# Hand-over of the four ada_raw slots from the adaLN prologue (units shared by TensorE and VectorE) to the half loads of the first FFN

A Trainium2 kernel in raw Bass, reviewed for correctness before it was run.

## The reference

~~~python
import math
import jax, jax.numpy as jnp
from jax import lax
import numpy as np
D_MODEL = 2048
BATCH = 1
SEQ = 256
DEPTH = 1
GRID_W = 64
CTX_LEN = 256
D_FF = 5632
N_MOD = 9
EPS = 1e-6
HG_WIDTH = D_MODEL // 2
HG_HEADS = 8
HG_DK = HG_WIDTH // HG_HEADS
HG_DV = HG_WIDTH // HG_HEADS
CHUNK = 64
HY_WIDTH = D_MODEL - HG_WIDTH
FILT_EMB = 33
FILT_ORDER = 64
DECAY_TARGET = 1e-2
DECAY_FAST_PCT = 0.3
DECAY_SLOW_PCT = 1.5
COL_Q = 3 * HG_WIDTH
COL_G = 4 * HG_WIDTH
COL_HY = 5 * HG_WIDTH
IN_COLS = 5 * HG_WIDTH + 3 * HY_WIDTH
kernel_name = 'hybrid_hgrn2_hyena_macaron_dit'
F32 = jnp.float32
def _rmsnorm(x, g):
    xf = x.astype(F32)
    y = xf * lax.rsqrt(jnp.mean(xf * xf, axis=-1, keepdims=True) + EPS)
    return (y * g.astype(F32)).astype(x.dtype)
def _modulate(h, shift, scale):
    return h * (1 + scale) + shift
def _swiglu(h, w1, w3, w2):
    return (jax.nn.silu(h @ w1) * (h @ w3)) @ w2
def _flip(a):
    return jnp.flip(a, axis=1)
def _heads(a):
    return a.reshape(a.shape[:-1] + (HG_HEADS, a.shape[-1] // HG_HEADS))
def _hgrn_gates(a, lb):
    a = a.astype(F32)
    logf = jnp.log(lb + (1 - lb) * jax.nn.sigmoid(a))
    k = (1 - lb) * jax.nn.sigmoid(-a)
    return _heads(k), _heads(logf)
def _hgrn_inputs(p, lb):
    k_f, g_f = _hgrn_gates(p[..., :HG_WIDTH], lb[0])
    k_b, g_b = _hgrn_gates(p[..., HG_WIDTH:2 * HG_WIDTH], lb[1])
    v = _heads(p[..., 2 * HG_WIDTH:COL_Q].astype(F32))
    return k_f, g_f, k_b, g_b, v
def _query(p):
    return _heads(p[..., COL_Q:COL_G].astype(F32)) * (HG_DK ** -0.5)
def _hgrn_scan(q, k, v, logf, s0):
    bsz, n, h, _ = q.shape
    dv = v.shape[-1]
    nc = n // CHUNK
    def to_chunks(a):
        return a.reshape(bsz, nc, CHUNK, h, a.shape[-1]).transpose(1, 0, 3, 2, 4)
    lower_tri = jnp.tril(jnp.ones((CHUNK, CHUNK), dtype=bool))[:, :, None]
    def step(s, inp):
        qc, kc, vc, gc = inp
        b = jnp.cumsum(gc, axis=2)
        o = jnp.einsum('bhtk,bhkv->bhtv', qc * jnp.exp(b), s)
        rel = jnp.exp(jnp.where(lower_tri, b[:, :, :, None, :] - b[:, :, None, :, :], -jnp.inf))
        scores = jnp.einsum('bhtk,bhtsk,bhsk->bhts', qc, rel, kc)
        o = o + jnp.einsum('bhts,bhsv->bhtv', scores, vc)
        b_end = b[:, :, -1:, :]
        s = jnp.exp(b_end[:, :, 0, :, None]) * s + jnp.einsum('bhsk,bhsv->bhkv', kc * jnp.exp(b_end - b), vc)
        return s, o
    s_fin, o = lax.scan(step, s0, (to_chunks(q), to_chunks(k), to_chunks(v), to_chunks(logf)))
    o = o.transpose(1, 0, 3, 2, 4).reshape(bsz, n, h, dv)
    return o, s_fin
def _final_state(k, v, logf):
    cum = jnp.cumsum(logf, axis=1)
    return jnp.einsum('blhk,blhv->bhkv', k * jnp.exp(cum[:, -1:] - cum), v)
def _bidir_hgrn(q, k_f, g_f, k_b, g_b, v, s_f, s_b):
    o_f, s_f = _hgrn_scan(q, k_f, v, g_f, s_f)
    o_b, s_b = _hgrn_scan(_flip(q), _flip(k_b), _flip(v), _flip(g_b), s_b)
    return o_f + _flip(o_b), s_f, s_b
def _hgrn_readout(o, g, gain):
    o = o * lax.rsqrt(jnp.mean(o * o, axis=-1, keepdims=True) + EPS) * gain.astype(F32).reshape(HG_HEADS, HG_DV)
    o = o.reshape(o.shape[:2] + (HG_WIDTH,))
    return (o * jax.nn.silu(g.astype(F32))).astype(g.dtype)
def _short_conv(u, w, b, on_grid):
    shape = u.shape
    if on_grid:
        rows = shape[1] // GRID_W
        u = u.reshape(shape[0], rows, GRID_W, shape[2])
    pad = [(0, 0)] * (u.ndim - 2) + [(1, 1), (0, 0)]
    up = jnp.pad(u, pad)
    y = up[..., :-2, :] * w[0] + up[..., 1:-1, :] * w[1] + up[..., 2:, :] * w[2] + b
    return y.reshape(shape)
def _hyena_spectrum(n, w1, b1, w2, b2, w3, b3, freq, w_out):
    w1, b1, w2, b2, w3, b3, freq, w_out = [a.astype(F32) for a in (w1, b1, w2, b2, w3, b3, freq, w_out)]
    pos = jnp.arange(n, dtype=F32)
    t = pos / max(n - 1, 1)
    bands = (FILT_EMB - 1) // 2
    fb = jnp.linspace(1e-4, bands - 1, bands, dtype=F32)
    ang = (2 * math.pi / n) * pos[:, None] * fb[None, :]
    z = jnp.concatenate([t[:, None], jnp.cos(ang), -jnp.sin(ang)], axis=-1)
    hid = jnp.sin(freq * (z @ w1 + b1))
    hid = jnp.sin(freq * (hid @ w2 + b2))
    hid = jnp.sin(freq * (hid @ w3 + b3))
    h = (hid @ w_out).reshape(n, 2, 2, HY_WIDTH)
    deltas = jnp.abs(jnp.linspace(math.log(DECAY_TARGET) / DECAY_SLOW_PCT,
                                  math.log(DECAY_TARGET) / DECAY_FAST_PCT, HY_WIDTH, dtype=F32))
    h = h * jnp.exp(-t[:, None] * deltas)[:, None, None, :]
    h_fwd = h[:, :, 0]
    h_bwd = h[1:, :, 1]
    l1 = jnp.sum(jnp.abs(h_fwd), axis=0) + jnp.sum(jnp.abs(h_bwd), axis=0)
    filt = jnp.concatenate([h_fwd, jnp.zeros((1, 2, HY_WIDTH), F32), h_bwd[::-1]], axis=0) / l1
    return jnp.fft.rfft(filt, axis=0)
def _long_conv(u, spec, d):
    n = u.shape[1]
    uf = u.astype(F32)
    y = jnp.fft.irfft(jnp.fft.rfft(uf, n=2 * n, axis=1) * spec, n=2 * n, axis=1)[:, :n]
    return (y + d.astype(F32) * uf).astype(u.dtype)
def _hyena(p, spec, d, conv_w, conv_b, on_grid):
    u = _short_conv(p, conv_w, conv_b, on_grid)
    v, x1, x2 = jnp.split(u, 3, axis=-1)
    z = x1 * _long_conv(v, spec[:, 0], d[0])
    return x2 * _long_conv(z, spec[:, 1], d[1])
def setup_inputs(seed: int = 0) -> dict:
    key = jax.random.key(seed)
    ks = iter(jax.random.split(key, 40))
    def nrm(shape, scale):
        return jax.random.normal(next(ks), shape, F32) * scale
    def gain(shape):
        return 1.0 + nrm(shape, 0.02)
    return {
        'x': nrm((BATCH, SEQ, D_MODEL), 1.0),
        'c': nrm((BATCH, D_MODEL), 1.0),
        'ctx': nrm((BATCH, CTX_LEN, D_MODEL), 1.0),
        'c_ctx': nrm((D_MODEL,), 1.0),
        'ada_w': nrm((DEPTH, D_MODEL, N_MOD * D_MODEL), D_MODEL ** -0.5),
        'ada_b': nrm((DEPTH, N_MOD * D_MODEL), 0.02),
        'norm_ffn1': gain((DEPTH, D_MODEL)),
        'ffn1_w1': nrm((DEPTH, D_MODEL, D_FF), D_MODEL ** -0.5),
        'ffn1_w3': nrm((DEPTH, D_MODEL, D_FF), D_MODEL ** -0.5),
        'ffn1_w2': nrm((DEPTH, D_FF, D_MODEL), D_FF ** -0.5),
        'norm_mix': gain((DEPTH, D_MODEL)),
        'w_in': nrm((DEPTH, D_MODEL, IN_COLS), D_MODEL ** -0.5),
        'hg_lb_logits': nrm((2, DEPTH + 1, HG_WIDTH), 0.5),
        'hg_norm': gain((DEPTH, HG_WIDTH)),
        'hy_conv_w': nrm((DEPTH, 3, 3 * HY_WIDTH), 3 ** -0.5),
        'hy_conv_b': nrm((DEPTH, 3 * HY_WIDTH), 0.02),
        'filt_w1': nrm((DEPTH, FILT_EMB, FILT_ORDER), FILT_EMB ** -0.5),
        'filt_b1': nrm((DEPTH, FILT_ORDER), 0.1),
        'filt_w2': nrm((DEPTH, FILT_ORDER, FILT_ORDER), FILT_ORDER ** -0.5),
        'filt_b2': nrm((DEPTH, FILT_ORDER), 0.1),
        'filt_w3': nrm((DEPTH, FILT_ORDER, FILT_ORDER), FILT_ORDER ** -0.5),
        'filt_b3': nrm((DEPTH, FILT_ORDER), 0.1),
        'filt_freq': 1.0 + nrm((DEPTH, FILT_ORDER), 0.1),
        'filt_w_out': nrm((DEPTH, FILT_ORDER, 4 * HY_WIDTH), FILT_ORDER ** -0.5),
        'hy_d': nrm((DEPTH, 2, HY_WIDTH), 0.1),
        'w_out': nrm((DEPTH, D_MODEL, D_MODEL), D_MODEL ** -0.5),
        'norm_ffn2': gain((DEPTH, D_MODEL)),
        'ffn2_w1': nrm((DEPTH, D_MODEL, D_FF), D_MODEL ** -0.5),
        'ffn2_w3': nrm((DEPTH, D_MODEL, D_FF), D_MODEL ** -0.5),
        'ffn2_w2': nrm((DEPTH, D_FF, D_MODEL), D_FF ** -0.5),
        'final_norm': gain((D_MODEL,)),
    }
def reference(x, c, ctx, c_ctx, ada_w, ada_b, norm_ffn1, ffn1_w1, ffn1_w3, ffn1_w2, norm_mix, w_in,
              hg_lb_logits, hg_norm, hy_conv_w, hy_conv_b, filt_w1, filt_b1, filt_w2, filt_b2, filt_w3,
              filt_b3, filt_freq, filt_w_out, hy_d, w_out, norm_ffn2, ffn2_w1, ffn2_w3, ffn2_w2, final_norm):
    bsz, lat_len, _ = x.shape
    ctx_len = ctx.shape[1]
    lower = jnp.cumsum(jax.nn.softmax(hg_lb_logits.astype(F32), axis=1), axis=1)
    zero_state = jnp.zeros((bsz, HG_HEADS, HG_DK, HG_DV), F32)
    y = ctx
    for l in range(DEPTH):
        last = l == DEPTH - 1
        mx = [m[:, None, :] for m in jnp.split(jax.nn.silu(c) @ ada_w[l] + ada_b[l], N_MOD, axis=-1)]
        mc = jnp.split(jax.nn.silu(c_ctx) @ ada_w[l] + ada_b[l], N_MOD, axis=-1)
        filt = (filt_w1[l], filt_b1[l], filt_w2[l], filt_b2[l], filt_w3[l], filt_b3[l], filt_freq[l], filt_w_out[l])
        lb = lower[:, l]
        x = x + 0.5 * mx[2] * _swiglu(_modulate(_rmsnorm(x, norm_ffn1[l]), mx[0], mx[1]),
                                      ffn1_w1[l], ffn1_w3[l], ffn1_w2[l])
        y = y + 0.5 * mc[2] * _swiglu(_modulate(_rmsnorm(y, norm_ffn1[l]), mc[0], mc[1]),
                                      ffn1_w1[l], ffn1_w3[l], ffn1_w2[l])
        hc = _modulate(_rmsnorm(y, norm_mix[l]), mc[3], mc[4])
        if last:
            pc = hc @ w_in[l][:, :COL_Q]
            kcf, gcf, kcb, gcb, vc = _hgrn_inputs(pc, lb)
            s_f = _final_state(kcf, vc, gcf)
            s_b = _final_state(_flip(kcb), _flip(vc), _flip(gcb))
        else:
            pc = hc @ w_in[l]
            kcf, gcf, kcb, gcb, vc = _hgrn_inputs(pc, lb)
            o_c, s_f, s_b = _bidir_hgrn(_query(pc), kcf, gcf, kcb, gcb, vc, zero_state, zero_state)
            mix_c = jnp.concatenate([
                _hgrn_readout(o_c, pc[..., COL_G:COL_HY], hg_norm[l]),
                _hyena(pc[..., COL_HY:], _hyena_spectrum(ctx_len, *filt), hy_d[l], hy_conv_w[l], hy_conv_b[l], False),
            ], axis=-1)
            y = y + mc[5] * (mix_c @ w_out[l])
            y = y + 0.5 * mc[8] * _swiglu(_modulate(_rmsnorm(y, norm_ffn2[l]), mc[6], mc[7]),
                                          ffn2_w1[l], ffn2_w3[l], ffn2_w2[l])
        hx = _modulate(_rmsnorm(x, norm_mix[l]), mx[3], mx[4])
        px = hx @ w_in[l]
        kxf, gxf, kxb, gxb, vx = _hgrn_inputs(px, lb)
        o_x, _, _ = _bidir_hgrn(_query(px), kxf, gxf, kxb, gxb, vx, s_f, s_b)
        mix_x = jnp.concatenate([
            _hgrn_readout(o_x, px[..., COL_G:COL_HY], hg_norm[l]),
            _hyena(px[..., COL_HY:], _hyena_spectrum(lat_len, *filt), hy_d[l], hy_conv_w[l], hy_conv_b[l], True),
        ], axis=-1)
        x = x + mx[5] * (mix_x @ w_out[l])
        x = x + 0.5 * mx[8] * _swiglu(_modulate(_rmsnorm(x, norm_ffn2[l]), mx[6], mx[7]),
                                      ffn2_w1[l], ffn2_w3[l], ffn2_w2[l])
    return _rmsnorm(x, final_norm)
_drawn_inputs = setup_inputs
def setup_inputs(seed=0):
    import zlib
    import numpy as np
    out = dict(_drawn_inputs(seed))
    spreads = {}
    factors = {'ctx': 3.244,
     'norm_ffn1': 5.679,
     'norm_mix': 4.281,
     'hg_norm': 22.471,
     'hy_conv_b': 64.0,
     'filt_b1': 4.866,
     'filt_b2': 3.637,
     'filt_b3': 4.102,
     'filt_freq': 8.0,
     'norm_ffn2': 22.208,
     'final_norm': 7.88}
    for name, (base, spread) in spreads.items():
        noise = np.random.default_rng([zlib.crc32(name.encode()), seed]).standard_normal(out[name].shape)
        drawn = base * np.exp(spread * noise) if base else spread * noise
        out[name] = __import__('jax').numpy.asarray(drawn.astype(out[name].dtype))
    for name, factor in factors.items():
        out[name] = (out[name] * factor).astype(out[name].dtype)
    return out
~~~

## The kernel before

This version failed with a data race:

~~~text
RaceCondition: Single-core race (core 0)
WRITE(ada_raw2) without proper synchronization with prior op WRITE(ada_raw2) that updates ada_in2 to 144, but this WRITE only waited on ada_in2 >= 128. Both are SDMA packets (numbered per (queue, engine) ring, over the whole run, in the order their producers registered them): prior is packets on HWDGE queue of SP (qSPDynamicHW) engines 0,1,2,3,4,5,6,7,8,9,10,11,12,13,14,15 (#72 on engine 0); current is packets on HWDGE queue of SP (qSPDynamicHW) engines 0,1,2,3,4,5,6,7,8,9,10,11,12,13,14,15 (#75 on engine 0): same ring (engine 0), but no packet from #72 up to (not including) #75 carries DMB or [cut]
Prior Instruction I-204 :  SP DMACopy wait:S[ada_c]>=27 out=[dt.float32@ada_raw2_set:[[1024, 128], [1, 1024]]] in=[dt.float32@in_ada_w_dram_set+33033216:[[18432, 128], [1, 1024]]] queue=qSPDynamicHW mode=Copy oob_is_err=True cce_op=AluOpType.bypass single_packet=False ant_dge_precooked=True  update:S[ada_in2]+=16
Current Instruction I-210 :  SP DMACopy wait:S[ada_c]>=27 out=[dt.float32@ada_raw2_set:[[1024, 128], [1, 1024]]] in=[dt.float32@in_ada_w_dram_set+4722688:[[18432, 128], [1, 1024]]] queue=qSPDynamicHW mode=Copy oob_is_err=True cce_op=AluOpType.bypass single_packet=False ant_dge_precooked=True  update:S[ada_in2]+=16
~~~

Parts that the change does not touch are left out, as marked.

~~~python
from contextlib import ExitStack
import numpy as np
import concourse.bass as bass
from concourse import mybir
F32 = mybir.dt.float32
F32R = mybir.dt.float32r
I32 = mybir.dt.int32
ACT = mybir.ActivationFunctionType
ALU = mybir.AluOpType
P = 128
D = 2048
KB = D // P
SEQ = 256
CTX = 256
TB = SEQ // P
FF = 5632
CHUNK = 512
FBLK = CHUNK // P
N_CHUNK = FF // CHUNK
N_MOD = 9
EPS = 1e-6
HEADS = 8
PAIRS = HEADS // 2
DK = 128
HG = HEADS * DK
HY = D - HG
GRID_W = 64
FILT_EMB = 33
FILT_ORDER = 64
LEVELS = 8
UNIT = 1024
RING = 4
KG = KB // 4
TWO_PI = 2.0 * np.pi
U_FFN1 = 0
U_CTX = U_FFN1 + 24 * N_CHUNK
U_HG = U_CTX + 12 * PAIRS
U_HY = U_HG + 20 * PAIRS
U_OUT = U_HY + 12 * PAIRS
U_FFN2 = U_OUT + 4 * (KB // 2)
U_END = U_FFN2 + 24 * N_CHUNK
ADA_FIRST = 3
HALF = 1024
ADA_BEFORE = 4
ADA_FIRST_H = 2 * ADA_FIRST
ADA_BOTH = 4
ADA_LATENT = 4
ADA_UNITS = ADA_BEFORE * KB
ADA_PE = (1, 3, 5, 7, 9, 11, 13, 14, 15)
WIDE = 8
LAST_RING = ADA_UNITS - 8
def on_pe(g):
    return g % KB in ADA_PE
def pe_before(g):
    return sum(on_pe(n) for n in range(g))
def dve_before(g):
    return g - pe_before(g)
def ada_slot(g):
    return g % WIDE if g < LAST_RING else g % RING
ADA_START = dve_before(ADA_UNITS)
SPEC_FIRST, SPEC_EVERY = 8, 12
T_COS, T_SIN, T_COSN, T_SINN, T_ITR, T_ITI = 0, 512, 1024, 1280, 1792, 2304
T_COLS = 2816
# ... lines 64 to 98 left out
class Units:
    def __init__(self, base, it=0, per=0):
        self.base, self.it, self.per = base, it, per
    def slot(self, j):
        return j % RING
    def number(self, j):
        return self.it * self.per + (self.base + j) if self.per else self.base + j
    def loads(self, j):
        n = (self.base + j) // RING + 1
        return self.it * (self.per // RING) + n if self.per else n
def build(nc, i, out):
    with ExitStack() as life:
        def sem(name):
            return life.enter_context(nc.semaphore(name))
        def sb(name, shape, dt=F32, scope=life):
            return scope.enter_context(nc.sbuf_tensor(name, shape, dt))
        x_res = sb("x_res", [P, KB, SEQ])
        raw = [sb(f"raw{s}", [P, UNIT]) for s in range(RING)]
        w_hi = [sb(f"w_hi{s}", [P, UNIT], F32R) for s in range(RING)]
        wide = ExitStack()
        ada_over = [sb(f"ada_over{s}", [P, UNIT], scope=wide) for s in range(RING)]
        wide.close()
        w_lo = [sb(f"w_lo{s}", [P, UNIT], F32R) for s in range(RING)]
        ident = sb("ident", [P, P])
        ones_d = sb("ones_d", [P, P])
# ... lines 124 to 149 left out
        y_res = sb("y_res", [P, KB, CTX], scope=ffn1)
        ada_raw = [sb(f"ada_raw{s}", [P, UNIT], scope=ffn1) for s in range(RING)]
        first = ExitStack()
        dft = sb("dft", [P, T_COLS], scope=first)
# ... lines 154 to 244 left out
        bank = [life.enter_context(nc.psum_tensor(f"bank{n}", [P, 512], F32)) for n in range(8)]
        spec_dram = nc.dram_tensor("spec_spill", [2, P, 6, HY], F32, kind="Internal").ap()
        raw_in = [sem(f"raw_in{s}") for s in range(RING)]
        hi_done = sem("hi_done")
        lo_done = sem("lo_done")
        w_used = sem("w_used")
        ada_in = [sem(f"ada_in{s}") for s in range(RING)]
        wide_in = ada_in + [sem(f"wide_in{s}") for s in range(RING, WIDE)]
        ada_x = sem("ada_x")
        ada_c = sem("ada_c")
        ada_used = sem("ada_used")
        ada_pe = sem("ada_pe")
        ada_out = sem("ada_out")
        small_in = sem("small_in")
        c_in = sem("c_in")
        mlp_in = sem("mlp_in")
        x_in = sem("x_in")
        y_in = sem("y_in")
        dft_in = sem("dft_in")
        window_in = sem("window_in")
        memsets = sem("memsets")
        rows_t = sem("rows_t")
        cols_done = sem("cols_done")
        silu_done = sem("silu_done")
        tr_done = sem("tr_done")
        tr_out = sem("tr_out")
        lb_act = sem("lb_act")
        lb_dve = sem("lb_dve")
        fm_pe = sem("fm_pe")
        fm_arg = sem("fm_arg")
        fm_sin = sem("fm_sin")
        fm_dve = sem("fm_dve")
        fs_in = sem("fs_in")
        fs_taps_pe = sem("fs_taps_pe")
        fs_taps = sem("fs_taps")
        fs_abs = sem("fs_abs")
        fs_l1 = sem("fs_l1")
        fs_inv = sem("fs_inv")
        fs_norm = sem("fs_norm")
        fs_spec = sem("fs_spec")
        fs_out = sem("fs_out")
        fs_dma = sem("fs_dma")
        fs_tz = sem("fs_tz")
        fs_hyd = sem("fs_hyd")
        def norm_sems(tag, names):
            return {n: sem(f"{tag}_{n}") for n in names}
        STATS, SPLIT = ("sq", "sum", "mean", "root", "rstd"), ("xn", "hi", "lo")
        n1, nctx, n2 = [norm_sems(t, STATS + SPLIT) for t in ("n1", "nc", "n2")]
        nx, nf = norm_sems("nx", SPLIT), norm_sems("nf", STATS)
        mod_done = sem("mod_done")
        def ffn_sems(tag):
            return {n: sem(f"{tag}_{n}") for n in ("silu", "gmul", "ghi", "glo", "bdone", "bfree")}
        fa, fb_ = ffn_sems("ffn1"), ffn_sems("ffn2")
        def chain_sems(tag, names):
            return {n: sem(f"{tag}_{n}") for n in names}
        cs = chain_sems("ctx", ("cur", "gate", "log", "v", "k", "init", "sum", "sumb", "exp", "kd", "tpe", "tok", "st", "stout"))
        xs = chain_sems("hg", ("cur", "gate", "log", "v", "k", "init", "sum", "exp", "kq", "score", "pred",
                               "tpe", "tok", "ope", "osq", "mean", "root", "rstd", "on", "mix"))
        ys = chain_sems("hy", ("cur", "spec", "tab", "cb", "conv", "tpe", "ut", "specfree", "fft", "prod", "yf", "inv", "z"))
        msk_in = sem("msk_in")
        ms = chain_sems("wout", ("hi", "lo", "res"))
        fin = chain_sems("fin", ("o", "tr", "ev", "dma"))
        def load_unit(sy, un, j, src):
            n = un.number(j)
            if not (isinstance(n, int) and n < RING):
                sy.wait_ge(lo_done, n - RING + 1)
            a = src.shape[1]
            sy.dma_start(raw[un.slot(j)][:].rearrange("p (a c) -> p a c", a=a), src).then_inc(raw_in[un.slot(j)], 16)
        def col_src(w, kg, c0):
            return w[kg * 4 * P:(kg + 1) * 4 * P, bass.ds(c0, 256)].rearrange("(k p) c -> p k c", p=P)
        def row_src(w, chunk, q):
            return w[bass.ds(chunk * CHUNK, CHUNK), q * 256:(q + 1) * 256].rearrange("(f p) c -> p f c", p=P)
        def round_unit(ac, un, j):
            ac.wait_ge(raw_in[un.slot(j)], un.loads(j) * 16)
            ac.wait_ge(w_used, un.number(j) + 1)
            nc.scalar.activation(w_hi[un.slot(j)][:], raw[un.slot(j)][:], ACT.Copy).then_inc(hi_done, 1)
        def rest_unit(ve, un, j):
            ve.wait_ge(hi_done, un.number(j) + 1)
            nc.vector.tensor_tensor(w_lo[un.slot(j)][:], raw[un.slot(j)][:], w_hi[un.slot(j)][:].bitcast(F32),
                                    ALU.subtract).then_inc(lo_done, 1)
        def used(un, j):
            return un.number(j) + 1 + RING
        AHEAD = 3
        def three_pass(o, slot, c0, hi, lo, start, stop):
            nc.tensor.matmul(o, w_hi[slot][:, c0:c0 + P], hi, start=start, stop=False, skip_group_check=True)
            nc.tensor.matmul(o, w_hi[slot][:, c0:c0 + P], lo, start=False, stop=False, skip_group_check=True)
            return nc.tensor.matmul(o, w_lo[slot][:, c0:c0 + P], hi, start=False, stop=stop, skip_group_check=True)
        def col_unit(pe, un, j, kg, outs2, hi, lo, shared):
            pe.wait_ge(lo_done, un.number(j) + 1)
            for k in range(4):
                kb = 4 * kg + k
                for b in range(2):
                    last = three_pass(outs2[b], un.slot(j), k * 256 + b * P, hi(kb), lo(kb),
                                      kb == 0 and (b == 0 or not shared), kb == KB - 1)
            last.then_inc(w_used, 1)
        def square_block(ac, s, src, kb):
            if kb >= 2:
                ac.wait_ge(s["sum"], kb - 1)
            for t, part in enumerate(src):
                ins = nc.scalar.activation(sq[kb % 2][:, t * 256:(t + 1) * 256], part[:, kb, :], ACT.Square)
            ins.then_inc(s["sq"], 1)
        def sum_block(ve, s, kb, ntok):
            ve.wait_ge(s["sq"], kb + 1)
            if kb == 0:
                nc.vector.tensor_copy(sq_sum[:, 0:ntok], sq[0][:, 0:ntok]).then_inc(s["sum"], 1)
            else:
                ve.wait_ge(s["sum"], kb)
                nc.vector.tensor_tensor(sq_sum[:, 0:ntok], sq_sum[:, 0:ntok], sq[kb % 2][:, 0:ntok],
                                        ALU.add).then_inc(s["sum"], 1)
        def root_act(ac, s, ntok, at=7):
            ac.wait_ge(s["mean"], 1)
            nc.scalar.activation(root[:, 0:ntok], bank[at][:, 0:ntok], ACT.Sqrt, bias=EPS).then_inc(s["root"], 1)
        def rstd_dve(ve, s, order):
            ve.wait_ge(s["root"], 1)
            for t in order:
                nc.vector.reciprocal(rstd[:, t * 256:(t + 1) * 256], root[:, t * 256:(t + 1) * 256]).then_inc(s["rstd"], 1)
        def norm_pe(pe, s, ntok, at=7):
            pe.wait_ge(s["sum"], KB)
            nc.tensor.matmul(bank[at][:, 0:ntok], ones_d[:], sq_sum[:, 0:ntok], start=True, stop=True).then_inc(s["mean"], 1)
        def modulate_dve(ve, s, which, src, lo, tcs, r0=0, halves_done=1, first=0, end=KB):
            shift = (0, 3, 6)[which]
            ve.wait_ge(s["rstd"], halves_done)
            def scaled(kb):
                if kb >= 2:
                    ve.wait_ge(s["lo"], kb - 1)
                for t, part in enumerate(src):
                    ins = nc.vector.scalar_tensor_tensor(
                        out=xn[kb % 2][:, t * 256:(t + 1) * 256], in0=part[:, kb, :],
                        scalar=scale_a[:, which, kb, tcs[t]:tcs[t] + 1], in1=rstd[:, r0 + t * 256:r0 + (t + 1) * 256],
                        op0=ALU.mult, op1=ALU.mult)
                ins.then_inc(s["xn"], 1)
            scaled(first)
            for kb in range(first, end):
                if kb + 1 < end:
                    scaled(kb + 1)
                ve.wait_ge(s["hi"], kb + 1)
                for t in range(len(src)):
                    ins = nc.vector.scalar_tensor_tensor(
                        out=lo(t, kb), in0=xn[kb % 2][:, t * 256:(t + 1) * 256],
                        scalar=mods[:, shift, kb, tcs[t]:tcs[t] + 1], in1=s["hi_ap"](t, kb).bitcast(F32),
                        op0=ALU.add, op1=ALU.subtract)
                ins.then_inc(s["lo"], 1)
        def modulate_act(ac, s, which, hi, tcs):
            shift = (0, 3, 6)[which]
            for kb in range(KB):
                ac.wait_ge(s["xn"], kb + 1)
                for t in range(len(tcs)):
                    ins = nc.scalar.activation(hi(t, kb), xn[kb % 2][:, t * 256:(t + 1) * 256], ACT.Identity,
                                               bias=mods[:, shift, kb, tcs[t]:tcs[t] + 1])
                ins.then_inc(s["hi"], 1)
        def column(vectors, kb, t):
            return vectors[:, bass.ds(kb, 1), t:t + 1].rearrange("p a c -> p (a c)")
        n1["hi_ap"] = lambda t, kb: h1_hi[:, t, kb, :]
        nctx["hi_ap"] = lambda t, kb: hc_hi[:, kb, :]
        n2["hi_ap"] = lambda t, kb: h2_hi[:, kb, :]
        def ffn_loops(eng, base, body, loops):
            start = 0
            for count, ada in loops:
                if count == 1:
                    body(Units(base + 16 + 24 * start), start, ada, 0)
                else:
                    with eng.Fori(0, count) as it:
                        body(Units(base + 16 + 24 * start, it, 24), it + start if start else it, ada, it)
                start += count
        F1_LOOPS = ((1, 3), (ADA_BOTH, 2), (ADA_LATENT, 1), (N_CHUNK - 2 - ADA_BOTH - ADA_LATENT, 0))
        F2_LOOPS = ((N_CHUNK - 1, 0),)
        def ada_steps(j, ada):
            if ada in (2, 4):
                return [(0, j)] if 0 <= j < KB else []
            if ada in (1, 3):
                if 0 <= j < 8:
                    return [(0, 2 * j), (0, 2 * j + 1)]
                if ada == 1 and 11 <= j < 19:
                    return [(1, 2 * (j - 11)), (1, 2 * (j - 11) + 1)]
            return []
        ADA_SUM_AT = {4: {15: 0}, 3: {9: 0}, 2: {18: 0}, 1: {10: 0, 21: 1}, 0: {}}
        ADA_TAKE_AT = {4: {}, 3: {10: 0}, 2: {19: 0}, 1: {11: 0, 22: 1}, 0: {}}
        def ada_half(ada, it, n):
            if ada >= 3:
                return ADA_BEFORE + (4 - ada)
            return it + ADA_FIRST_H if ada == 2 else it * 2 + (ADA_FIRST_H + ADA_BOTH + n)
        def ada_done(ada, it, n, m):
            return (ada_half(ada, it, n) - ADA_BEFORE) * KB + (ADA_START + m)
        def ada_streams(ada):
            return 1 if ada == 1 else 2
        def ada_tiles(ada, n):
            return ada_even[n:n + 1] if ada == 1 else ada_even
        def ffn_sync(sy, base, w1, w3, w2, loops):
            un = Units(base)
            first = len(loops) > 1
            for j in range(AHEAD if first else 0, 16):
                load_unit(sy, un, j, col_src((w1, w3)[j // 4 % 2], j % 4, j // 8 * 256))
                if first:
                    for n, m in ada_steps(j - 1, 4) + (ada_steps(j - 2, 4) + ada_steps(j - 3, 4) + ada_steps(j - 4, 4) if j == AHEAD else []):
                        load_half(sy, 4, 0, n, m)
            def body(un, c, ada, it):
                for j in range(24):
                    if 8 <= j < 16:
                        load_unit(sy, un, j, row_src(w2, c, j - 8))
                    else:
                        load_unit(sy, un, j, col_src(w3 if j // 4 % 2 else w1, j % 4, (c + 1) * CHUNK + (256 if j >= 16 else 0)))
                    for n, m in ada_steps(j - 3, ada):
                        load_half(sy, ada, it, n, m)
                    if ada == 3 and j == 0:
                        load_half(sy, 4, 0, 0, KB - 1)
            ffn_loops(sy, base, body, loops)
            un = Units(base + 16 + 24 * (N_CHUNK - 1))
            for j in range(8):
                load_unit(sy, un, j, row_src(w2, N_CHUNK - 1, j))
        ada_w = i["ada_w"][0]
        def load_half(sy, ada, it, n, m):
            sy.wait_ge(ada_x, ada_done(ada, it, n, m - 3))
            sy.wait_ge(ada_c, ada_done(ada, it, n, m - 3) if ada > 1 else ADA_START + (2 + ADA_BOTH) * KB)
            sy.dma_start(ada_raw[m % RING][:], ada_w[m % KB * P:(m % KB + 1) * P, bass.ds(ada_half(ada, it, n) * HALF, HALF)]
                         ).then_inc(ada_in[m % RING], 16)
        def ada_landed(eng, ada, it, n, m):
            before = sum(ada_slot(g) == m % RING for g in range(ADA_UNITS))
            eng.wait_ge(ada_in[m % RING], ((ada_half(ada, it, n) - ADA_BEFORE) * (KB // RING) + (before + m // RING + 1)) * 16)
        def ada_step(ve, ada, it, n, m):
            ada_landed(ve, ada, it, n, m)
            src = ada_raw[m % RING][:]
            if m == 0:
                ve.wait_ge(ada_pe, ada_half(ada, it, n) + (0 if n else 1))
            for t, total in enumerate(ada_tiles(ada, n)):
                done = (ada_x, ada_c)[t]
                if m == 0:
                    nc.vector.tensor_scalar(total, src, silu_c[:, m, t:t + 1], None, ALU.mult).then_inc(done, 1)
                else:
                    ve.wait_ge(done, ada_done(ada, it, n, m))
                    nc.vector.scalar_tensor_tensor(out=total, in0=src, scalar=silu_c[:, m, t:t + 1],
                                                   in1=total, op0=ALU.mult, op1=ALU.add).then_inc(done, 1)
        def wide_landed(eng, g):
            nth = sum(ada_slot(n) == ada_slot(g) for n in range(g + 1))
            eng.wait_ge(wide_in[ada_slot(g)], 16 * nth)
        def load_wide(sy, g):
            users = [n for n in range(g) if ada_slot(n) == ada_slot(g)]
            if users:
                if on_pe(users[-1]):
                    sy.wait_ge(ada_used, pe_before(users[-1] + 1))
                else:
                    sy.wait_ge(ada_x, dve_before(users[-1] + 1))
                    sy.wait_ge(ada_c, dve_before(users[-1] + 1))
            sy.dma_start(ada_wide[ada_slot(g)][:], ada_w[g % KB * P:(g % KB + 1) * P, g // KB * HALF:(g // KB + 1) * HALF]
                         ).then_inc(wide_in[ada_slot(g)], 16)
        def ada_vector(ve, g):
            wide_landed(ve, g)
            m, src = g % KB, ada_wide[ada_slot(g)][:]
            if m == 0 and g >= 2 * KB:
                ve.wait_ge(ada_pe, g // KB)
            for t, total in enumerate((ada_even, ada_odd)[g // KB % 2]):
                done = (ada_x, ada_c)[t]
                if m == 0:
                    nc.vector.tensor_scalar(total, src, silu_c[:, m, t:t + 1], None, ALU.mult).then_inc(done, 1)
                else:
                    ve.wait_ge(done, dve_before(g))
                    nc.vector.scalar_tensor_tensor(out=total, in0=src, scalar=silu_c[:, m, t:t + 1],
                                                   in1=total, op0=ALU.mult, op1=ALU.add).then_inc(done, 1)
        def ada_total(pe, sums, to, streams, fresh):
            for b in range(HALF // P):
                for t in range(streams):
                    ins = nc.tensor.matmul(bank[to][:, 2 * b + t:2 * b + t + 1], sums[t][:, b * P:(b + 1) * P],
                                           ones_1[:, 0:1], start=fresh and b == 0 and t == 0, stop=True,
                                           skip_group_check=True)
            ins.then_inc(ada_pe, 1)
        mods_flat = mods[:].rearrange("p m k t -> p (m k) t")
        def ada_finish(ve, half, to):
            ve.wait_ge(ada_pe, half + 2)
            bias = cols[0][:, half * 8:(half + 1) * 8].rearrange("p (k a) -> p k a", a=1).to_broadcast([P, 8, 2])
            nc.vector.tensor_tensor(mods_flat[:, half * 8:(half + 1) * 8, :], bank[to][:, 0:16].rearrange("p (b t) -> p b t", t=2),
                                    bias, ALU.add).then_inc(ada_out, 1)
            ve.wait_ge(ada_out, half + 2)
        def ada_take(ve, half, to, streams):
            ve.wait_ge(ada_pe, half + 2)
            nc.vector.tensor_copy(mods_flat[:, bass.ds(half * 8, 8), 0:streams],
                                  bank[to][:, 0:16].rearrange("p (b t) -> p b t", t=2)[:, :, 0:streams]).then_inc(ada_out, 1)
        DOWN = {512: (4, 5, 6), 256: (4, 5, 6, 7)}
        def up_bank(b, ntok):
            return bank[b][:, 0:ntok] if ntok == 512 else bank[b // 2][:, b % 2 * 256:(b % 2 + 1) * 256]
        SUB_FIRST, SUB_LOOP = (3, 7, 7, 11, 15, 15), (3, 7, 15, 19, 23, 23)
        def ffn_pe(pe, s, base, hi, lo, g_hi, g_lo, ntok, loops, split):
            downs = DOWN[ntok]
            def out(b):
                return up_bank(b, ntok)
            def up(un, j, kg, part, sub, c):
                if kg == 0:
                    if not (isinstance(c, int) and c == 0 and sub == 0):
                        pe.wait_ge(s["gmul"] if part else s["silu"], c * FBLK + (2 * sub))
                col_unit(pe, un, j, kg, [out(2 * part), out(2 * part + 1)], hi, lo, ntok == 256)
            def down(un, j, jj, c):
                if jj == 0:
                    pe.wait_ge(s["glo"], c * FBLK + FBLK)
                pe.wait_ge(lo_done, un.number(j) + 1)
                for q in range(2):
                    d = 2 * jj + q
                    before = d - len(downs) if d >= len(downs) else 15 - (15 - d) % len(downs) - KB
                    pe.wait_ge(s["bfree"], c * KB + (before + 1 + KB))
                    for f in range(FBLK):
                        last = three_pass(bank[downs[d % len(downs)]][:, 0:ntok], un.slot(j), f * 256 + q * P,
                                          g_hi[f][:], g_lo[f][:], f == 0, f == FBLK - 1)
                    last.then_inc(w_used if q else s["bdone"], 1)
            def ada_sums(j, ada, it):
                if j in ADA_SUM_AT[ada]:
                    n = ADA_SUM_AT[ada][j]
                    pe.wait_ge(ada_x, ada_done(ada, it, n, KB))
                    if ada > 1:
                        pe.wait_ge(ada_c, ada_done(ada, it, n, KB))
                    pe.wait_ge(ada_out, ada_half(ada, it, n) + 1)
                    ada_total(pe, ada_tiles(ada, n), 7, ada_streams(ada), True)
            un = Units(base)
            for j in range(16):
                if j < 4:
                    pe.wait_ge(split, 4 * (j + 1))
                up(un, j, j % 4, j // 4 % 2, j // 8, 0)
                if len(loops) > 1:
                    ada_sums(j, 4, 0)
            def body(un, c, ada, it):
                for j in range(24):
                    if 8 <= j < 16:
                        down(un, j, j - 8, c)
                    else:
                        up(un, j, j % 4, j // 4 % 2, 1 if j >= 16 else 0, c + 1)
                    ada_sums(j, ada, it)
            ffn_loops(pe, base, body, loops)
            un = Units(base + 16 + 24 * (N_CHUNK - 1))
            for j in range(8):
                down(un, j, j, N_CHUNK - 1)
        def ffn_act(ac, s, base, g, g_hi, ntok, loops, norm, res):
            def silu(un, j, sub, c):
                ac.wait_ge(w_used, used(un, j))
                for b in range(2):
                    if not (isinstance(c, int) and c == 0):
                        ac.wait_ge(s["glo"], c * FBLK + (2 * sub + b + 1 - FBLK))
                    nc.scalar.activation(g[2 * sub + b], up_bank(b, ntok), ACT.Silu).then_inc(s["silu"], 1)
            def ghi(sub, c):
                for b in range(2 * sub, 2 * sub + 2):
                    ac.wait_ge(s["gmul"], c * FBLK + (b + 1))
                    nc.scalar.activation(g_hi[b][:], g[b], ACT.Copy).then_inc(s["ghi"], 1)
            def step(un, j, at, c):
                round_unit(ac, un, j + AHEAD)
                if j in (at[0], at[3]):
                    silu(un, j, 0 if j == at[0] else 1, c)
                if j in (at[2], at[5]):
                    ac.wait_ge(w_used, used(un, j))
                    ghi(0 if j == at[2] else 1, c)
            un = Units(base)
            for j in range(16):
                step(un, j, SUB_FIRST, 0)
            def body(un, c, ada, it):
                for j in range(24):
                    step(un, j, SUB_LOOP, c + 1)
            ffn_loops(ac, base, body, loops)
            un = Units(base + 16 + 24 * (N_CHUNK - 1))
            for j in range(8):
                if un.number(j + AHEAD) < U_END:
                    round_unit(ac, un, j + AHEAD)
                for kb in range(2 * j, 2 * j + 2):
                    ac.wait_ge(s["bfree"], KB * N_CHUNK + kb + 1)
                    square_block(ac, norm, res, kb)
        def ffn_dve(ve, s, base, g, g_hi, g_lo, ntok, res, gt, loops, norm):
            ve.sem_inc(s["bfree"], KB)
            downs = DOWN[ntok]
            def gmul(un, j, sub, c):
                ve.wait_ge(w_used, used(un, j))
                for b in range(2):
                    n = 2 * sub + b
                    ve.wait_ge(s["silu"], c * FBLK + (n + 1))
                    nc.vector.tensor_tensor(g[n], g[n], up_bank(2 + b, ntok), ALU.mult).then_inc(s["gmul"], 1)
            def glo(sub, c):
                for b in range(2 * sub, 2 * sub + 2):
                    ve.wait_ge(s["ghi"], c * FBLK + (b + 1))
                    nc.vector.tensor_tensor(g_lo[b][:], g[b], g_hi[b][:].bitcast(F32), ALU.subtract).then_inc(s["glo"], 1)
            def add(un, j, jj, c, norm=None):
                if jj == 0:
                    ve.wait_ge(s["bfree"], c * KB + KB)
                    ve.wait_ge(mod_done, 8 if len(loops) > 1 else 12)
                if jj == 4 and len(loops) > 1:
                    ve.wait_ge(mod_done, 10)
                for q in range(2):
                    d = 2 * jj + q
                    if q == 0:
                        ve.wait_ge(s["bdone"], c * 8 + (jj + 1))
                    else:
                        ve.wait_ge(w_used, used(un, j))
                    for t, part in enumerate(res):
                        ins = nc.vector.scalar_tensor_tensor(
                            out=part[:, d, :], in0=bank[downs[d % len(downs)]][:, t * 256:(t + 1) * 256],
                            scalar=gate[:, gt, d, t:t + 1], in1=part[:, d, :], op0=ALU.mult, op1=ALU.add)
                    ins.then_inc(s["bfree"], 1)
                    if norm and d:
                        sum_block(ve, norm, d - 1, ntok)
            def step(un, j, at, c):
                if j in (at[1], at[4]):
                    gmul(un, j, 0 if j == at[1] else 1, c)
                if j in (at[2], at[5]):
                    glo(0 if j == at[2] else 1, c)
            un = Units(base)
            for j in range(16):
                rest_unit(ve, un, j + AHEAD)
                if len(loops) > 1:
                    for n, m in ada_steps(j, 4):
                        ada_step(ve, 4, 0, n, m)
                step(un, j, SUB_FIRST, 0)
            def gate_half(half):
                ada_finish(ve, half, 7)
                k0 = half % 2 * 8
                nc.vector.tensor_scalar(gate[:, 0, k0:k0 + 8, :], mods[:, 2, k0:k0 + 8, :], 0.5, None, ALU.mult).then_inc(mod_done, 2)
            def body(un, c, ada, it):
                for j in range(24):
                    rest_unit(ve, un, j + AHEAD)
                    if ada == 3 and j == 0:
                        gate_half(4)
                    for n, m in ada_steps(j, ada):
                        ada_step(ve, ada, it, n, m)
                    if ada == 3 and j == 10:
                        gate_half(5)
                    if 8 <= j < 16:
                        add(un, j, j - 8, c)
                    step(un, j, SUB_LOOP, c + 1)
                    if ada in (1, 2) and j in ADA_TAKE_AT[ada]:
                        ada_take(ve, ada_half(ada, it, ADA_TAKE_AT[ada][j]), 7, ada_streams(ada))
            ffn_loops(ve, base, body, loops)
# ... lines 666 to 673 left out
        ROWS = [
# ... lines 675 to 683 left out
        C_ROWS = [(0, i["c"][0]), (16, i["c_ctx"])]
        N_COLS = (128, 120, 96, 32)
        C_GAIN = {0: 16, 1: 32, 2: 48}
        w_in = i["w_in"][0]
        CTX_COLS = (0, HG, 2 * HG)
        HG_COLS = (0, HG, 3 * HG, 2 * HG, 4 * HG)
        HY_COLS = (5 * HG, 5 * HG + HY, 5 * HG + 2 * HY)
        block = life.enter_context(nc.Block())
        @block.sync
        def _(sy):
# ... lines 694 to 705 left out
            sy.dma_start(dft[:], i["t_dft"]).then_inc(dft_in, 16)
            for g in range(6, ADA_UNITS):
                if g == LAST_RING:
                    for j in range(AHEAD):
# ... lines 710 to 797 left out
        SMALL = 16 * len(ROWS)
        MLP_SMALL = 16 * 8
        SUMS_AT = (6, 7)
        SPEC_BANKS = (0, 1, 2, 3, 5)
        def spec_step(o, after):
            q, r = divmod(o - SPEC_FIRST - after, SPEC_EVERY)
            return q if r == 0 and 0 <= q < 4 else None
        @block.tensor
        def _(pe):
            pe.sem_inc(w_used, RING)
            pe.sem_inc(ada_pe, 1)
            def turn(n, after):
# ... lines 810 to 833 left out
            def unit(g):
# ... lines 835 to 840 left out
                for b in range(HALF // P):
                    ins = nc.tensor.matmul(bank[SUMS_AT[h % 2]][:, 2 * b:2 * b + 2], ada_wide[ada_slot(g)][:, b * P:(b + 1) * P],
                                           silu_c[:, m, :], start=(m == ADA_PE[0] and b == 0),
                                           stop=False, skip_group_check=True)
                ins.then_inc(ada_used, 1)
            def total(h):
                pe.wait_ge(ada_x, dve_before((h + 1) * KB))
# ... lines 848 to 867 left out
            def spectra(q, o):
                tab, part = ((T_COS, tsum), (T_COS + P, tsum), (T_SIN, tdif), (T_SIN + P, tdif), (T_COSN, tsum))[o]
                pe.wait_ge(fs_norm, q + 1)
                pe.wait_ge(dft_in, 16)
                if q == 0 and o == 4:
                    pe.wait_ge(cols_done, 4)
                for a in range(TB):
# ... lines 875 to 880 left out
            layer(0)
            for o in range(ADA_UNITS):
                if o in (1, 2, 4, 5):
                    for g in range(4):
# ... lines 885 to 941 left out
            with pe.Fori(0, PAIRS) as it:
# ... lines 943 to 971 left out
                for n in range(4):
# ... lines 973 to 976 left out
                    for h in range(2):
                        for a in range(TB):
                            at = 2 * h + a
                            other = 2 * h + 1 - a
                            left, right = ((vtok[:, at, :], prob[:, at, :]),
                                           (s_cur[:, h, :], lq[1][:, h, a * P:(a + 1) * P]),
                                           (s_cur[:, 2 + h, :], lk[1][:, h, a * P:(a + 1) * P]),
                                           (vtok[:, other, :], cross[:, other, :]))[n]
                            ins = nc.tensor.matmul(bank[2][:, at * P:(at + 1) * P], left, right, start=(n == 0 and at == 0),
                                                   stop=(n == 3), skip_group_check=True)
                ins.then_inc(xs["ope"], 1)
                pe.wait_ge(xs["osq"], it + 1)
                nc.tensor.matmul(bank[7][:], ones_h[:], osq[:], start=True, stop=True).then_inc(xs["mean"], 1)
            HY_STEPS = {4: (0, 0), 5: (1, 0), 7: (2, 0), 9: (0, 1), 10: (1, 1)}
# ... lines 991 to 1054 left out
        def _(ac):
# ... lines 1056 to 1077 left out
            def spectrum(q, n):
                if q and n == 0:
                    ac.wait_ge(fs_dma, 32 * q)
                ac.wait_ge(fs_spec, 5 * q + n + 1)
# ... lines 1082 to 1096 left out
            ac.wait_ge(tr_out, 16)
            for o in range(7, ADA_UNITS):
                if 7 <= o < 15:
                    square_block(ac, n1, [x_res, y_res], 2 * (o - 7))
# ... lines 1101 to 1170 left out
            EXP_AT = (8, 10, 12, 13, 14, 15, 16, 17, 18)
# ... lines 1172 to 1253 left out
        def _(ve):
# ... lines 1255 to 1294 left out
            MAGIC = 1.5 * 2.0 ** 23
# ... lines 1296 to 1298 left out
            PI = float(np.nextafter(np.float32(np.pi), np.float32(0)))
# ... lines 1300 to 1355 left out
            ve.wait_ge(silu_done, 1)
            for o in range(ADA_UNITS):
                if o in (1, 4, 7):
                    angles(o // 3)
# ... lines 1360 to 1387 left out
            def norm_scale(which, m, streams):
                g = C_GAIN[which]
                for t in range(streams):
                    nc.vector.scalar_tensor_tensor(out=scale_a[:, which, :, t], in0=mods[:, m, :, t], scalar=1.0,
                                                   in1=cols[1][:, g:g + KB], op0=ALU.add, op1=ALU.mult)
            ve.wait_ge(ada_used, pe_before(LAST_RING))
            for j in range(AHEAD):
                rest_unit(ve, Units(0), j)
# ... lines 1396 to 1582 left out
_INS = ['x', 'c', 'ctx', 'c_ctx', 'ada_w', 'ada_b', 'norm_ffn1', 'ffn1_w1', 'ffn1_w3', 'ffn1_w2', 'norm_mix', 'w_in',
# ... lines 1584 to 1586 left out
def kernel(**inputs):
# ... lines 1588 to 1591 left out
    for name, a in [(n, inputs[n]) for n in _INS] + list(shape_tables().items()):
        a = np.ascontiguousarray(a)
        arrays[f"in_{name}_dram"] = a
        args[name] = nc.dram_tensor(f"in_{name}_dram", a.shape, mybir.dt.from_np(a.dtype), kind="ExternalInput").ap()
    out = nc.dram_tensor("out_0_dram", (1, SEQ, D), F32, kind="ExternalOutput").ap()
# ... lines 1597 to 1600 left out
~~~

## The change

The adaLN projection streams 64 prologue units through eight and then four SBUF slots, some consumed by TensorE and some by VectorE. It then goes on with half-width loads into the same four `ada_raw` slots while the first FFN runs. The added wait makes the first four loads of that second phase also wait on `ada_used`, so that TensorE has finished with each slot's last prologue unit before SP overwrites it. The existing `ada_x` and `ada_c` waits stay as the guard for VectorE's units.

~~~diff
--- before.py
+++ after.py
@@ -452,8 +452,10 @@
             for j in range(8):
                 load_unit(sy, un, j, row_src(w2, N_CHUNK - 1, j))
         ada_w = i["ada_w"][0]
         def load_half(sy, ada, it, n, m):
+            if ada == 4 and m < RING:
+                sy.wait_ge(ada_used, pe_before(ADA_UNITS - RING + m + 1))
             sy.wait_ge(ada_x, ada_done(ada, it, n, m - 3))
             sy.wait_ge(ada_c, ada_done(ada, it, n, m - 3) if ada > 1 else ADA_START + (2 + ADA_BOTH) * KB)
             sy.dma_start(ada_raw[m % RING][:], ada_w[m % KB * P:(m % KB + 1) * P, bass.ds(ada_half(ada, it, n) * HALF, HALF)]
                          ).then_inc(ada_in[m % RING], 16)
~~~

## The check

The check is the build for the chip, then a run in the instruction-level simulator with its race detector on. The run must end, and the outputs must be finite and agree with the reference within bounds. The ways it can end:

A. it passes
B. a data race: two accesses to the same memory (SBUF, PSUM or DRAM) that nothing orders, a PSUM bank conflict among them
C. a semaphore race: a wait that different increments can meet, or an increment or clear that is not ordered with a wait and can change what the wait sees
D. deadlock or hang: instructions wait on each other for ever, whether the build finds the cycle, the simulator stops, or the run times out
E. NaN or inf turns up in an output or on the way
F. wrong values: finite, but they differ from the reference by more than the check allows
G. a read of memory that was never written or still holds another tile's data, or an access out of bounds
H. the build refuses the kernel: no space, an operand or instruction that the hardware rules do not allow, or a check of the builder such as low-precision accumulation
I. the chip stops the program with an error

## The review, before the run

**The old race.** The current write's offset, 4722688 = 256·18432 + 4·1024, is half 4, m=2. The prior write's, 33033216 = 1792·18432 + 3·1024, is half 3, m=14, so g=62. `ADA_PE` contains 14, so TensorE consumes g=62, and `ada_x`/`ada_c` say nothing about it.

**Counts.** Each half has 9 PE units and 7 DVE units (m = 0, 2, 4, 6, 8, 10, 12). Over four halves that is 36 `ada_used` increments, and `ADA_START` = 28. `LAST_RING` is 56, so from there `ada_slot` is g % 4. The last prologue users of slots 0..3 are g = 60 (DVE), 61 (PE), 62 (PE) and 63 (PE).

**New wait, slot by slot.**
- m=1: `pe_before(62)` = 34, which is TensorE done with g=61. Right.
- m=2: `pe_before(63)` = 35, which is TensorE done with g=62. Right; this closes the reported race.
- m=3: `pe_before(64)` = 36, which is g=63. Right.
- m=0: `pe_before(61)` = 33. The last user g=60 has m=12, a VectorE unit, so this wait only proves g=59 is done. The guard must come from `ada_x` and `ada_c`.

**VectorE guard for m=0.** `ada_done(4, 0, 0, m - 3)` gives (4-4)·16 + 28 - 3 = 25. VectorE reaches 25 at g=54, 26 at g=56, 27 at g=58 and 28 only at g=60. The `m - 3` offset counts back as if each of the last prologue units raised `ada_x`, but g = 61, 62 and 63 do not. The needed value is 28.

**Does program order on SP rescue m=0?** `ffn_sync` at j = AHEAD = 3 emits `ada_steps(2)`, then `ada_steps(1)`, then `ada_steps(0)`, so the order is m=2, m=1, m=0. The ring numbers #72 and #75 fit this, with g=63 and one unit load between them. SP has therefore already waited for `ada_x` and `ada_c` >= 27 and `ada_used` >= 35. The wait for 28 belongs to m=3, issued at j=4, after m=0. The load into `ada_raw[0]` is thus unordered with VectorE's read of g=60.

**Other orderings.** `ada_used` >= 35 means TensorE passed unit 62. The visible TensorE wait for 28 is in `total(3)`, `pe.wait_ge(ada_x, dve_before((h + 1) * KB))`, which needs the whole half and so presumably follows unit 63. The spectrum waits on VectorE start from o = 8 + after + 12q with q ≤ 3, so they probably refer to work before o=60. Sharing SP's queue does not by itself order unit 60's load before this one: the Trainium skill's page "DMA: Bandwidth & Descriptors" says transfers on one engine and queue may finish writing out of order. The old report applies that rule too.

**Expected report.** It should name `ada_raw0`. Slot 0 has nine prologue loads (seven below 56, then g=56 and g=60), so `ada_in0` reaches 144 with g=60. SP's knowledge through `ada_x` >= 27 reaches only g=56, that is 128. This is the same pattern as the old failure, on another slot.

**Checked and found safe.**
- m ≥ 4 in phase 4: m=4 waits for 29, which is m=0 consumed. The rest follow.
- Phase 3, m=0 waits for 44 - 3 = 41, which is phase 4's m=12 consumed.
- `ada_landed`: nine loads before for slot 0, then one per four m; the counts agree.
- Deadlock: `ada_used` ends at 36, no new wait exceeds it, and units 61 to 63 are loaded earlier in SP's order.
- `ada_used` is incremented only by TensorE, in order, and never cleared in the code shown.
- Shapes, dtypes, PSUM banks and numerics are untouched by the change.

**Least trust.** `sy.wait_ge(ada_x, ada_done(ada, it, n, m - 3))` for ada=4, m=0. The hidden TensorE lines could order it by accident, but that is unlikely.

Chances: A 9%, B 83%, C 2%, D 3%, E 0.5%, F 1%, G 1%, H 0.4%, I 0.1%.

Forecast: B

## The result

The version failed with a data race.

~~~text
RaceCondition: Single-core race (core 0)
WRITE(ada_raw0) without proper synchronization with prior op READ(ada_raw0) which is DVE instruction #178, but this WRITE is only synchronized with DVE instructions through #176. The current op is SDMA packets on HWDGE queue of SP (qSPDynamicHW) engines 0,1,2,3,4,5,6,7,8,9,10,11,12,13,14,15 (#77 on engine 0).
Prior Instruction I-11856 : DVE TensorScalarPtr wait:S[ada_c]>=27 out=[dt.float32@ada_odd2_set+1024:[[2048, 128], [1, 1024]]] in=[dt.float32@ada_raw0_set:[[1024, 128], [1, 1024]], dt.float32@silu_c_set+25:[[32, 128], [1, 1]], dt.float32@ada_odd2_set+1024:[[2048, 128], [1, 1024]]] op0=AluOpType.mult reverse0=False op1=AluOpType.add reverse1=False apply_transpose=False is_tensor_scalar_addr=False is_scalar_tensor_tensor=True is_tensor_tensor_scan=False negate_second_output=False  update:S[ada_c]++1
Current Instruction I-219 :  SP DMACopy wait:S[ada_c]>=25 out=[dt.float32@ada_raw0_set:[[1024, 128], [1, 1024]]] in=[dt.float32@in_ada_w_dram_set+4096:[[18432, 128], [1, 1024]]] queue=qSPDynamicHW mode=Copy oob_is_err=True cce_op=AluOpType.bypass single_packet=False ant_dge_precooked=True  update:S[ada_in0]+=16
~~~

## The repair

A later version passed the same check. Against the failing version:

~~~diff
--- before.py
+++ after.py
@@ -448,21 +448,27 @@
                     if ada == 3 and j == 0:
                         load_half(sy, 4, 0, 0, KB - 1)
             ffn_loops(sy, base, body, loops)
             un = Units(base + 16 + 24 * (N_CHUNK - 1))
             for j in range(8):
                 load_unit(sy, un, j, row_src(w2, N_CHUNK - 1, j))
         ada_w = i["ada_w"][0]
         def load_half(sy, ada, it, n, m):
             if ada == 4 and m < RING:
-                sy.wait_ge(ada_used, pe_before(ADA_UNITS - RING + m + 1))
-            sy.wait_ge(ada_x, ada_done(ada, it, n, m - 3))
-            sy.wait_ge(ada_c, ada_done(ada, it, n, m - 3) if ada > 1 else ADA_START + (2 + ADA_BOTH) * KB)
+                before = ADA_UNITS - RING + m
+                if on_pe(before):
+                    sy.wait_ge(ada_used, pe_before(before + 1))
+                else:
+                    sy.wait_ge(ada_x, dve_before(before + 1))
+                    sy.wait_ge(ada_c, dve_before(before + 1))
+            else:
+                sy.wait_ge(ada_x, ada_done(ada, it, n, m - 3))
+                sy.wait_ge(ada_c, ada_done(ada, it, n, m - 3) if ada > 1 else ADA_START + (2 + ADA_BOTH) * KB)
             sy.dma_start(ada_raw[m % RING][:], ada_w[m % KB * P:(m % KB + 1) * P, bass.ds(ada_half(ada, it, n) * HALF, HALF)]
                          ).then_inc(ada_in[m % RING], 16)
         def ada_landed(eng, ada, it, n, m):
             before = sum(ada_slot(g) == m % RING for g in range(ADA_UNITS))
             eng.wait_ge(ada_in[m % RING], ((ada_half(ada, it, n) - ADA_BEFORE) * (KB // RING) + (before + m // RING + 1)) * 16)
         def ada_step(ve, ada, it, n, m):
             ada_landed(ve, ada, it, n, m)
             src = ada_raw[m % RING][:]
             if m == 0:
~~~

## Why

**The fault.** The change adds a wait on `ada_used` before the first four half loads of the first FFN and leaves the VectorE guard as it was:

`sy.wait_ge(ada_x, ada_done(ada, it, n, m - 3))`

For `ada` = 4 and m = 0 this is 0·16 + 28 - 3 = 25, and the `ada_c` line gives the same number. The tool shows that value on the current instruction, `wait:S[ada_c]>=25`. Its source offset 4096 is row 0, column 4·1024, so it is half 4, m = 0.

The slot that this load overwrites, `ada_raw0`, was last used by prologue unit 60. There 60 % 16 = 12, which is not in `ADA_PE`, so VectorE consumes it. VectorE has finished 25 units at unit 54, 26 at 56, 27 at 58 and 28 only at 60. The load needs 28.

The `m - 3` offset assumes that each of the four previous slot users raised `ada_x` and `ada_c`. Within the half loads that holds for `ada_x`, and for `ada_c` while both streams run (for `ada` = 1 the `ada_c` wait is a fixed total). At the end of the prologue it does not, because units 61, 62 and 63 belong to TensorE.

The new wait cannot make up for this. For m = 0 it asks for `pe_before(61)` = 33, which means TensorE is done with unit 59, in another slot.

**How the message arises.** At j = 3 SP issues m = 2, then m = 1, then m = 0. The m = 2 load has already waited for 27, so SP knows of VectorE's work through unit 58. The prior read is unit 60: its wait is `ada_c` >= 27, which is `dve_before(60)`, and `silu_c_set+25` is m = 12, t = 1. "DVE instruction #178" against "only through #176" fits unit 60's two instructions following unit 58's last one; that numbering is an inference.

The hazard was in the earlier version too, with the same wait of 25. There m = 2 is issued first and was reported first. In this run the detector got past m = 2 and stopped at m = 0, so the added wait removed the reported race.

**The repair.** For `ada` = 4 and m < `RING`, `before = ADA_UNITS - RING + m` names the slot's last prologue unit, and `on_pe(before)` chooses the engine to wait for. For m = 0 the `else` branch waits for `dve_before(61)` = 28 on both `ada_x` and `ada_c`. Stream t = 0 raises one and stream t = 1 the other, so both of unit 60's reads are ordered before the overwrite. VectorE waited for that unit's own load before reading, so the older DMA is ordered as well. This is a cure, since the missing order now exists.

For m = 1, 2 and 3 the `ada_used` values remain 34, 35 and 36. The repair drops their `ada_x`/`ada_c` waits of 26, 27 and 28. That has nothing to do with the cure. The last VectorE unit in those slots is 58, in slot 2, and `load_wide` already waited for 27 before loading unit 62 there. The old formula moves unchanged into the outer `else` for m >= 4 and later halves.

**Not settled.** Each run printed one race. Whether it would also have objected to unit 60's DMA write against the new one is not shown.

## On a chip

It could do harm on a chip: nothing in the code shown holds the DMA back until VectorE has read unit 60, so the half-3 sums could take half 4's weights and come out finite but wrong, with no error. The Trainium skill's page "DMA: Bandwidth & Descriptors" says that SDMA engines do not wait on semaphores, so a semaphore wait that holds this load back has to sit on the issuing sequencer. How often the timing would lose was not run.

## The review in hindsight

The review was right in letter, slot and cause. The deciding step was to ask, for each of the four slots, which engine consumed its last prologue unit, and to set that against the number actually waited for: 25 where unit 60 needs 28. The second deciding step was SP's issue order m = 2, m = 1, m = 0, which leaves SP's knowledge at 27, because the wait for 28 comes with m = 3 one step later.

One prediction was off. Under "Expected report" it announced "the same pattern as the old failure, on another slot", a write against unit 60's own load on `ada_in0`. The tool reported the write against VectorE's read of unit 60. The review had named that read at the end of its paragraph on program order on SP, so the cause is unaffected; its choice of the first report rested on likeness to the old report, which did not carry over.

## What to carry to other kernels

When buffer slots pass from one phase to another and several engines consume them, find for each slot its last user, that user's engine and the exact semaphore value that user produces, then compare with the wait. A steady-state offset such as `m - 3` holds only while every slot's user raises the same counter, so work out the first trip around the ring separately. A race report may name one unordered pair out of several: after fixing it, check the sibling slots with numbers, since here the next run stopped on one of them.
